# A change to a kernel

A Trainium2 kernel in Tile. Each change is traced through the code before it is run; then its result is given, and at the end why.

## The inputs

From the reference program:

~~~python
D_MODEL = 2048
BATCH = 1
SEQ = 512
DEPTH = 1
CTX_LEN = 256
GRID_W = 64
HEAD_DIM = 128
ATT_W = (3 * D_MODEL) // 4
N_Q_HEADS = ATT_W // HEAD_DIM
N_KV_HEADS = 4
Q_PER_KV = N_Q_HEADS // N_KV_HEADS
KV_W = N_KV_HEADS * HEAD_DIM
FNET_W = D_MODEL // 4
N_FNET_GROUPS = 4
FNET_GROUP = FNET_W // N_FNET_GROUPS
ROPE_THETA = 10000.0
ROPE_AXIS_DIM = HEAD_DIM // 2
ROPE_NFREQ = ROPE_AXIS_DIM // 2
Q_BLOCK = 128
EPS = 1e-6
OFF_Q = 0
OFF_K = OFF_Q + ATT_W
OFF_V = OFF_K + KV_W
OFF_ZA = OFF_V + KV_W
OFF_UB = OFF_ZA + ATT_W
OFF_ZB = OFF_UB + FNET_W
OFF_GA = OFF_ZB + FNET_W
OFF_GB = OFF_GA + D_MODEL
IN_W = OFF_GB + D_MODEL
R_ZA = 0
R_UB = OFF_UB - OFF_ZA
R_ZB = OFF_ZB - OFF_ZA
R_GA = OFF_GA - OFF_ZA
R_GB = OFF_GB - OFF_ZA
kernel_name = "hybrid_gqa_fnet_gated_dit_block"
_drawn_inputs = setup_inputs
def setup_inputs(seed: int = 0) -> dict:
    key = jax.random.key(seed)
    ks = jax.random.split(key, 16)
    f32 = jnp.float32
    nrm = lambda k, shape, s: jax.random.normal(k, shape, f32) * s
    return {
        "x": nrm(ks[0], (BATCH, SEQ, D_MODEL), 1.0),
        "c": nrm(ks[1], (BATCH, D_MODEL), 1.0),
        "ctx": nrm(ks[2], (BATCH, CTX_LEN, D_MODEL), 1.0),
        "c_ctx": nrm(ks[3], (D_MODEL,), 1.0),
        "w_ada": nrm(ks[4], (DEPTH, D_MODEL, 3 * D_MODEL), D_MODEL ** -0.5),
        "b_ada": nrm(ks[5], (DEPTH, 3 * D_MODEL), 0.01),
        "norm_g": 1.0 + nrm(ks[6], (DEPTH, D_MODEL), 0.01),
        "w_in": nrm(ks[7], (DEPTH, D_MODEL, IN_W), D_MODEL ** -0.5),
        "q_norm_g": 1.0 + nrm(ks[8], (DEPTH, HEAD_DIM), 0.01),
        "k_norm_g": 1.0 + nrm(ks[9], (DEPTH, HEAD_DIM), 0.01),
        "w_proj_a": nrm(ks[10], (DEPTH, ATT_W, D_MODEL), ATT_W ** -0.5),
        "w_proj_b": nrm(ks[11], (DEPTH, FNET_W, D_MODEL), FNET_W ** -0.5),
        "w_out": nrm(ks[12], (DEPTH, D_MODEL, D_MODEL), D_MODEL ** -0.5),
        "final_g": 1.0 + nrm(ks[13], (D_MODEL,), 0.01),
    }
def setup_inputs(seed=0):
    import zlib
    import numpy as np
    out = dict(_drawn_inputs(seed))
    spreads = {}
    factors = {'ctx': 5.043,
     'b_ada': 8.0,
     'norm_g': 8.0,
     'q_norm_g': 8.0,
     'k_norm_g': 8.0,
     'final_g': 5.567}
    for name, (base, spread) in spreads.items():
        noise = np.random.default_rng([zlib.crc32(name.encode()), seed]).standard_normal(out[name].shape)
        drawn = base * np.exp(spread * noise) if base else spread * noise
        out[name] = __import__('jax').numpy.asarray(drawn.astype(out[name].dtype))
    for name, factor in factors.items():
        out[name] = (out[name] * factor).astype(out[name].dtype)
    return out
~~~

## The kernel

This version passes the check below. Parts that the changes do not touch are left out, as marked.

~~~python
from contextlib import ExitStack, nullcontext
import numpy as np
import concourse.bass as bass
import concourse.tile as tile
from concourse import mybir
from concourse._compat import with_exitstack
from concourse.masks import make_identity
F32 = mybir.dt.float32
F32R = mybir.dt.float32r
ACT = mybir.ActivationFunctionType
ALU = mybir.AluOpType
AX = mybir.AxisListType
PSUM = bass.MemoryType.PSUM
DRAM = bass.MemoryType.DRAM
P = 128
D = 2048
T = 512
C = 256
KK = D // P
HD = 128
NH = 12
NKV = 4
GQ = NH // NKV
NKEY = T + C
KT = NKEY // P
EPS = 1e-6
GRID = 64
THETA = 10000.0
# ... lines 29 to 35 stand in the diff
         + [(10, 2, 0, 4), (10, 2, 4, 2), (12, 2, 0, 4), (10, 2, 6, 2), (14, 2, 0, 4)] + [(12, 4, t, 2) for t in (4, 6)])
TURNS = {0: (0, 4, 1, 5, 2, 6, 3, 7), RAWS - 1: (0, 4, 1, 5, 2, 3, 6, 7)}
RAW = 4
HL, MORE_HL = 3, 2
FORMS = ("Z5", "S2", "S3", "S4")
CHAIN = ((0, 0), (0, 1), (1, 1), (1, 0))
PRODUCTS = (("P1", "A11", 0, "a"), ("Q5", "Z5", 1, "b"), ("P2", "A12", ((1, 0),), "a"), ("Q6", "S2", 2, "b"),
            ("P7", "S3", ((0, 0),), "c"), ("Q3", "S4", ((1, 1),), "b"), ("Q4", "A22", 3, "c"))
ONE_GROUP = ("P1", "Q5", "P2", "Q6", "P7", "Q3", "Q4")
OUT_GROUP = ("P1", "P2", "Q5", "Q6", "P7", "Q3", "Q4")
# ... lines 46 to 71 left out
def between(g, name, pc):
    f, ready = {"P1": ("Z5", True), "Q5": ("S3", True), "P2": ("S2", pc > 1), "Q6": ("S4", False),
                "P7": ("S4", True)}.get(name, (None, True))
    return [(f, pc % 2, ready)] if f and g == 0 and (pc > 1 or name == "P2") else []
XCH = [(0, 2), (2, 2), (4, 3), (7, 3), (10, 3), (13, 3)]
def start_pieces():
    off, r = 0, []
    for p in STEPS:
        cols = p[1] * p[3] * P
        r.append((off, cols) + p)
# ... lines 82 to 84 left out
def block_kernel(ctx, tc, xT, ctx_rows, ctx_toks, x, c_row, w_ss, w_gate, vecs, qkg, rope, dft_c, dft_s,
# ... lines 86 to 88 left out
    def region(name, side="left", **kw):
        st = ExitStack()
        return st, st.enter_context(tc.tile_pool(name=name, bufs=1, side=side, **kw))
# ... lines 92 to 106 left out
    b_d = dsc.tile([2, P, 2, T], F32, name="b_d")
    g_d = dsc.tile([2, 2, 4, P, 1024], F32, name="g_d")
    yb_d = dsc.tile([2, 4, P, 1024], F32, name="yb_d")
    pss, ps = region("ps", None, space=PSUM)
# ... lines 111 to 115 left out
    def slot(pool, shape, dt=F32):
        n = turns[pool] = turns.get(pool, -1) + 1
# ... lines 118 to 126 left out
    def split_from(src, hi, lo):
        first = nc.scalar.activation(hi, src, ACT.Copy)
        return first, nc.vector.tensor_tensor(lo, src, hi.bitcast(F32), op=ALU.subtract)
    todo, ahead = [], []
    chain, left = [], [0] * 4
    raw_pools, hl_pools = [(wp, RAW, "raw", RAW)], [wp] * HL
    class Piece:
        def __init__(self, key, parts, cols, n, kind="wp", stage=None, pc=0, nxt=None, dst=None, off=False):
            self.key, self.parts, self.cols, self.n, self.kind = key, parts, cols, n, kind
            self.stage, self.pc, self.nxt, self.dst = stage, pc, nxt, dst
            self.raws, self.out, self.aside, self.off = [], None, False, off
    def stream(key, src, *a, **k):
        todo.append(Piece(key, src if isinstance(src, list) else [src], *a, **k))
    def start_load():
        e = todo[0]
        if callable(e):
            if e():
                todo.pop(0)
                return True
            return False
        used = [p for a in ahead for p, _ in a.raws]
        free = [p for p in raw_pools for _ in range(p[1] - used.count(p))]
        if len(e.parts) > len(free) or e.stage == 0 and (not chain or left[e.pc]):
            return False
        todo.pop(0)
        for p, src in zip(free, e.parts):
            raw = p[0].tile([P, 1024], F32, tag=p[2], bufs=p[3], name=uid("wr"))[:, : e.cols]
            asked[0] = asks[0].dma_start(raw if len(src.shape) == 2 else raw.rearrange("p (i j c) -> p i j c", i=4, j=2), src)
            e.raws.append((p, raw))
# ... lines 156 to 158 left out
        ahead.append(e)
        return True
    may, asks, asked = [0], [nc.sync], [None]
    def load_more():
        while todo and len(ahead) < 8 and may[0] and start_load():
# ... lines 164 to 171 left out
    def hl_tiles():
        hl_pools.append(hl_pools.pop(0))
# ... lines 174 to 181 left out
    def split_piece(e):
        if e.out is not None or e.kind == "raw":
            return
        raws = [r for _, r in e.raws]
        src = raws.pop(0) if e.stage is None else chain[e.pc]
        for r in raws:
            nc.vector.tensor_tensor(src, src, r, op=ALU.add)
        if e.off:
            with ExitStack() as line:
                if e.key[1] in DIFF_IN_LINE:
                    line.enter_context(tc.issue_after(split_of[-2][1].ins))
                nc.vector.tensor_tensor(src, chain[e.pc], src, op=ALU.subtract)
        hi, lo = e.dst() if e.dst else hl_tiles()
        if isinstance(hi, Halves):
            for k in range(2):
                last_split.append(split_from(src[:, 512 * k : 512 * k + 512].rearrange("p (a c) -> p a c", a=2),
                                             hi.parts[k], lo.parts[k]))
        else:
            hi, lo = hi[:, : e.cols], lo[:, : e.cols]
            with ExitStack() as line:
                if in_line:
                    for i in last_split[-1]:
                        line.enter_context(tc.issue_after(i.ins))
                last_split.append(split_from(src, hi, lo))
        split_of.append(last_split[-1])
        if e.nxt is not None:
            nc.gpsimd.dma_start(chain[e.pc], e.nxt, accum_op=ALU.add)
        if e.stage == 3:
            left[e.pc] = 0
        r = lambda t: t if isinstance(t, Halves) else t.rearrange("p (n m) -> p n m", n=e.n)
        e.out = (r(hi), r(lo))
    def get(key):
        load_more()
        turn = [e for e in ahead if not e.aside]
        assert turn[0].key == key, (turn[0].key, key)
        for e in turn[: min(look[0], len(hl_pools))]:
            if e is turn[0] or e.key[0] != "V":
                split_piece(e)
        load_more()
        e = turn[0]
        ahead.remove(e)
        free.extend(p[0::2] for p, _ in e.raws if p in retired)
        return e.raws[0][1] if e.kind == "raw" else e.out
    def get_aside(key):
        while not any(e.key == key for e in ahead):
            assert start_load(), key
        e = next(e for e in ahead if e.key == key)
        ahead.remove(e)
        free.extend(p[0::2] for p, _ in e.raws if p in retired)
        load_more()
        return e.raws[0][1]
# ... lines 233 to 235 left out
    def take(shape, dt=F32, pool=None):
        p = next((p for p in free if p[0] is pool), free[0])
# ... lines 238 to 241 left out
    def give(*ts):
        free.extend(home.pop(id(t))[0] for t in ts)
    def mm3(o, ah, al, bh, bl, start, stop, cont=False):
        nc.tensor.matmul(o, ah, bh, start=start, stop=False, skip_group_check=cont)
        nc.tensor.matmul(o, ah, bl, start=False, stop=False, skip_group_check=cont)
        nc.tensor.matmul(o, al, bh, start=False, stop=stop, skip_group_check=cont)
# ... lines 248 to 256 left out
    nc.sync.dma_start(small, vecs)
    cvt, bada, ng = small[:, : 2 * KK], small[:, 2 * KK : 5 * KK], small[:, 5 * KK :]
    bsc1 = const.tile([P, KK], F32, name="bsc1")
    nc.vector.tensor_scalar(bsc1, bada[:, KK : 2 * KK], 1.0, None, op0=ALU.add)
    shift = const.tile([P, KK, 2], F32, name="shift")
    gain = const.tile([P, KK, 2], F32, name="gain")
    gcol = const.tile([P, KK], F32, name="gcol")
    gparts = const.tile([P, 2 * KK], F32, name="gparts")
    pairs = []
# ... lines 266 to 275 stand in the diff
        new = [take((1024,), F32R) for _ in range(2)]
        kept.setdefault(key, []).extend(new)
        return new
    class BranchWeights:
        def __init__(self, n):
            self.chunks = A_CHUNKS[n]
        def __getitem__(self, i):
            return w_pab[self.chunks[i[1]], 3 * i[0] + i[2]]
    def stream_product(name, g, w, by_dve, pieces=4):
        what = next(p[2] for p in PRODUCTS if p[0] == name)
        for pc in range(pieces):
            key = (name, g, pc)
            part = lambda i: w[CHAIN[i][0], CHAIN[i][1], pc]
            r = (pc + CHAIN_FROM.get(g, 0)) % 4
            if isinstance(what, tuple) and name == "P7" and g >= BRANCH_A:
                stream(key, [p7_d[g - BRANCH_A, pc]], 1024, 2, pc=r)
            elif isinstance(what, tuple):
                off = name == "P7"
                stream(key, [w[a, b, pc] for a, b in what], 1024, 2, pc=r, nxt=part(3) if off else None, off=off)
            else:
                stream(key, [part(what)] if what in by_dve else [], 1024, 2, stage=what, pc=r,
# ... lines 297 to 299 left out
    def stream_keys(g):
        stream(("K", g), flat(k_d[g]), NKEY, KT, "raw")
        stream(("V", g), flat(v_d[g]), NKEY, KT, dst=lambda: tiles(g))
# ... lines 303 to 306 left out
    for g in range(LAST + 1):
        for name in ONE_GROUP:
            if (g, name) == (LAST, "Q4"):
                stream_keys(0)
            if g == KV:
                f = CTX_FORMS.index(next(f for n, f, _, _ in PRODUCTS if n == name))
                stream(("cf", name), cf_d[:, :, f].rearrange("i p j c -> p i j c"), 1024, 8, dst=ctx_tiles)
            stream_product(name, g, w_g[g], BY_DVE_GATES)
            for pc in range(4):
                p = context_piece(g, name, pc)
                if p:
                    src, cols = (ctx_toks[p[1]], 1024) if p[0] == "cn" else (ctx_rows[p[1]], 4 * C)
                    stream(p, src, cols, 1, "raw")
                    todo.insert(len(todo) - 4 + pc, todo.pop())
            for pc in range(4):
                if (g, name, pc) in GATE_AT:
                    q = GATE_AT[g, name, pc]
                    stream(("gate", q), w_gate[q], 1024, 1, "raw")
                    e = todo.pop()
                    at = next(i for i, x in enumerate(todo) if x.key == (name, g, pc))
                    todo.insert(at + 1, e)
    for i in range(2):
        stream(("b", i), flat(b_d[i]), 1024, 2, dst=lambda: tiles("b"))
    q = NGATE
    for n, j in enumerate(CHUNKS):
        for pc in BRANCH_B:
            stream(("pab", j, pc), w_pab[j, pc], 1024, 2)
        for keys in (False, True):
            while q < 2 * KK and (GATE_STEPS[q - NGATE] < 12 * n + 9 or keys and n + 1 == NKV):
                stream(("gate", q), w_gate[q], 1024, 1, "raw")
# ... lines 337 to 339 left out
                stream_keys(n + 1)
    for n in range(2):
        for name in BRANCH_GROUP:
            stream_product(name, BRANCH_A + n, BranchWeights(n), (), 3)
    for name in OUT_GROUP:
        stream_product(name, 8, w_o[1], BY_DVE_OUT)
    for name in ONE_GROUP:
        stream_product(name, 9, w_o[0], BY_DVE_OUT)
    pst, ppool = region("part", "right")
# ... lines 349 to 355 stand in the diff
        with ExitStack() as line:
            if last_load[0] is not None and q is nc.sync:
                line.enter_context(tc.issue_after(last_load[0]))
            ins = q.dma_start(*a).ins
        if q is nc.sync:
            last_load[0] = ins
    def load_x(n):
        a, n = XCH[n]
        ask(nc.sync, xt[:, a : a + n, :], xT[:, a : a + n, :])
    def load_start():
# ... lines 366 to 369 left out
        last_load[0] = asked[0].ins
    def wada_load(kb):
        r = []
        for h in range(2):
            r.append(pap.tile([P, 8, 256], F32, tag="wada", bufs=4, name=uid("wa")))
# ... lines 375 to 378 left out
    for _ in range(2):
# ... lines 380 to 382 left out
    load_x(1)
    c2 = pap.tile([P, KK, 32], F32, name="c2")
    nc.vector.memset(c2, 0.0)
    rt = pap.tile([P, 1], F32, name="rt")
    ce = pap.tile([P, 2 * KK], F32, name="ce")
    with tc.issue_after(nc.scalar.activation(ce, cvt, ACT.Exp, scale=-1.0).ins):
        nc.scalar.activation(rt, ones[:, 0:1], ACT.Sqrt)
    nc.vector.tensor_scalar(ce, ce, 1.0, None, op0=ALU.add)
    nc.vector.reciprocal(ce, ce)
# ... lines 392 to 404 stand in the diff
    sq = [hm_tile([P, 2, T], F32, name=uid("sq")) for _ in range(KK // 2)]
    total = sq[0][:, 0, :]
    def squares(a, n):
        for q in range(a, a + n):
            v = sq[q // 2][:, q % 2, :]
            nc.scalar.activation(v, xt[:, q, :], ACT.Square)
            if q:
                nc.vector.tensor_tensor(total, total, v, op=ALU.add)
    two = [ps.tile([P, 512], F32, tag="b2", bufs=2, name=uid("pd")) for _ in range(2)]
    wacc = two[1][:, 256:]
    def warm(n):
        for _ in range(n):
            nc.tensor.matmul(wacc, ones, pick[:, 0:2, :].rearrange("p t c -> p (t c)"), start=True, stop=True)
    def matvec(kb, h):
        acc, w = two[kb % 2][:, :256], wada[kb][h]
        for k in range(8):
            j, n = k % 4, 8 * h + k
            nc.tensor.matmul(acc[32 * j : 32 * j + 32], c2[:, n, :], w[:, k, :], start=n < 4, stop=n >= KK - 4)
    o_of, sp_of = {}, {}
    def modulate(kb):
        for h in range(2):
            matvec(kb, h)
        o = o_of[kb] = pap.tile([P, 256], F32, tag="ada_o", bufs=2, name=uid("ado"))
        wada.pop(kb)
        return nc.scalar.copy(o, two[kb % 2][:, :256])
# ... lines 430 to 432 left out
    def columns(kb):
        sp = two[kb % 2][:, 256:]
        turned(sp, o_of.pop(kb))
        r = pap.tile([P, 2, 2], F32, tag="ada_r", bufs=2, name=uid("adr"))
        nc.vector.tensor_reduce(r, sp.rearrange("p (h g r) -> p h r g", h=2, g=4)[:, :, 0:2, :], axis=AX.X, op=ALU.add)
        nc.vector.tensor_scalar(gain[:, kb, :], r[:, 1, :], bsc1[:, kb : kb + 1], ng[:, kb : kb + 1],
                                op0=ALU.add, op1=ALU.mult)
        last = nc.vector.tensor_scalar(shift[:, kb, :], r[:, 0, :], bada[:, kb : kb + 1], None, op0=ALU.add)
        if kb < RAWS:
            nc.scalar.copy(sf[:, kb, 0:1], shift[:, kb, 0:1])
        return last
    start_raw = {}
    def shift_sums(kb):
        w, cacc = [t[:, i : i + 256] for t, n in start_raw.pop(kb) for i in range(0, n, 256)], two[kb % 2][:, 256:]
        for j in range(4):
            nc.tensor.matmul(cacc[32 * j : 32 * j + 32], sf[:, kb, :], w[j], start=True, stop=True)
        if kb == 0:
            nc.scalar.copy(csum, cacc)
        else:
            nc.vector.tensor_tensor(csum, cacc, csum, op=ALU.add)
    def shift_columns():
        sp = two[(RAWS - 1) % 2][:, 256:]
        turned(sp, csum)
        nc.scalar.copy(corr.rearrange("p (j i) -> p i j", j=4), sp.rearrange("p (i j r) -> p i j r", i=2, j=4)[:, :, :, 0])
    norm_acc = []
    def norm_sum():
        acc = bank3()
        norm_acc.append(acc)
        nc.tensor.matmul(acc, ones, total, start=True, stop=True)
        for t in range(4):
            k = slice(32 * t, 32 * t + 32)
            nc.scalar.activation(root[k], acc[k, t * P : t * P + P], ACT.Sqrt, bias=eps_t[k, 0:1], scale=1.0 / D)
        nc.vector.reciprocal(root, root)
    def norm_spread():
        acc = norm_acc[0]
        for t in range(4):
            nc.tensor.matmul(acc[:, t * P : t * P + P], pick[:, t, :], root, start=True, stop=True)
        return nc.scalar.copy(rx, acc)
    def rows_of(kb):
        if kb % 2 == 0:
            pairs.append([hm_tile([P, 2, T], F32R, name=uid(n)) for n in ("hh", "hl")])
# ... lines 474 to 479 left out
    def make_h(kb):
        if kb >= RAWS and hhi[kb] is None:
            rows_of(kb)
        v = xt[:, kb, :]
        nc.vector.scalar_tensor_tensor(v, v, gain[:, kb, 0:1], rx, op0=ALU.mult, op1=ALU.mult)
        act = nc.scalar.activation(hhi[kb], v, ACT.Identity, bias=shift[:, kb, 0:1])
        return nc.vector.scalar_tensor_tensor(hlo[kb], v, shift[:, kb, 0:1], hhi[kb].bitcast(F32),
                                              op0=ALU.add, op1=ALU.subtract), act
    def form_row(j):
        a, b = xt[:, j, :], xt[:, j + 8, :]
        h, i = divmod(j, 4)
        d = pap.tile([P, 1], F32, tag="d", bufs=2, name=uid("d"))
# ... lines 492 to 503 stand in the diff
        sums_u = [bank() for _ in range(4)]
        for p in start_pieces():
            kb, nk, t, nt = p[2:]
            if (kb, t) == (KK - 4, 4):
                yield 0
            raw = ahead[0].raws
            wh, wl = get(("start", p))
            if kb < RAWS:
                start_raw.setdefault(kb, []).append((raw[0][1], nt * P))
# ... lines 513 to 515 left out
            elif nt == 8:
                order = [order[i] for i in TURNS.get(kb, TURNS[0])]
            for tile in order:
                for i, k in tile:
                    whole_sum = t + i < 4
                    if not whole_sum and k == 0:
                        acc = bank3()
                    elif whole_sum:
                        acc = sums_u[t + i]
                    c = slice(P * i, P * i + P)
                    mm3(acc, wh[:, k, c], wl[:, k, c], hhi[kb + k], hlo[kb + k],
                        k == 0 and (not whole_sum or kb in (0, RAWS)), k == nk - 1, cont=whole_sum and kb not in (0, RAWS))
                if k == nk - 1 and (not whole_sum or kb + nk in (RAWS, KK)):
                    keep(t + i, acc, kb, nk)
                yield 3
    work = start_work()
    def some(n):
        for _ in range(n):
            next(work)
    def behind(ins):
        line = ExitStack()
# ... lines 537 to 544 stand in the diff
            load_more()
        may[0] = 0
    with tc.manual_schedule(engines={mybir.EngineType.PE}):
        warm(7)
        ins = modulate(0)
        with behind((ins, columns(0))):
            split_next()
        warm(5)
        ins = make_raw(0)
        with behind(ins):
            for _ in range(2):
                split_next()
            squares(*XCH[0])
        for kb in range(RAWS):
            if kb + 2 == RAWS:
                load_x(RAWS)
            wada[kb + 2] = wada_load(kb + 2)
            if kb + 2 < RAWS:
                load_x(kb + 2)
            some(5 if kb == 0 else 2)
            if kb == RAWS - 1:
                norm_sum()
            shift_sums(kb)
            copied = modulate(kb + 1)
            some(1 if kb == 0 else 2)
            with behind((copied, columns(kb + 1))):
                if kb:
                    split_next()
            if kb + 1 < RAWS:
# ... lines 574 to 591 stand in the diff
        ins = make_h(RAWS)
# ... lines 593 to 598 stand in the diff
        some(2)
        with behind((columns(6),)):
            spread_rows(6, 7)
        some(1)
        modulate(7)
# ... lines 604 to 615 stand in the diff
                    split_next()
                if kb == 6:
                    spread_rows(0, 1, 2, 3)
                for k in (kb, kb + 1):
                    if k >= 8:
                        form_row(k - 8)
                    if k - 6 < RAWS:
                        make_h(k - 6)
                if kb == KK - 2:
                    split_next()
                    split_next()
            ask_more(ins[1], 8)
            for k in (kb + 2, kb + 3):
                if k < KK:
                    wada[k] = wada_load(k)
            if kb == 6:
                some(8)
                for k in (8, 9):
                    modulate(k)
                    some(1)
                    columns(k)
# ... lines 637 to 642 stand in the diff
                modulate(kb + 3)
                some(1 if kb == 8 else 2)
                columns(kb + 2)
# ... lines 646 to 678 stand in the diff
    def channels(g):
        ah = fnp.tile([P, 4, 256], F32R, tag="ah", bufs=2, name=uid("ah"))
        al = fnp.tile([P, 4, 256], F32R, tag="al", bufs=2, name=uid("al"))
        for m2 in range(2):
            acc = bank()
            for i in range(2):
                mt = 2 * m2 + i
                s = slice(mt * P, (mt + 1) * P)
                mm3(acc[:, 256 * i : 256 * i + 256], uh[:, g, s], ul[:, g, s], fch[:, 0, :], fch[:, 1, :], True, True)
            split_from(acc.rearrange("p (i n) -> p i n", i=2), ah[:, 2 * m2 : 2 * m2 + 2, :], al[:, 2 * m2 : 2 * m2 + 2, :])
        AH[g] = ah, al
    def positions(g):
        ah, al = AH.pop(g)
        acc = bank()
        for e in range(2):
            o = acc[:, 256 * e : 256 * e + 256]
            n = slice(256 * e, 256 * e + 256)
# ... lines 696 to 702 stand in the diff
                                       alt(part[:, 4 + g, :]), op0=ALU.mult, op1=ALU.mult)
    def gate_b(g):
        z = part[:, 4 + g, :]
        e = fnp.tile([P, T], F32, tag="sil", bufs=1, name=uid("e"))
        nc.scalar.activation(e, z, ACT.Sigmoid)
        nc.vector.tensor_tensor(z, z, e, op=ALU.mult)
    channels(0)
    channels(1)
    for g in range(4):
# ... lines 712 to 715 left out
    ordered.close()
    fn.close()
    for i in range(2):
        nc.gpsimd.dma_start(b_d[i], part[:, 4 + 2 * i : 6 + 2 * i, :])
    pst.close()
    pss.close()
# ... lines 722 to 724 left out
    evs, evp = region("evp", "right", reuse_waits="tile")
    new_ev = lambda: evp.tile([P, 2, 512], F32, tag="ev", bufs=4, name=uid("ev"))
    qzs, qzp = region("qzp", "right", reuse_waits="tile")
    pgs, psp = region("psp", None, space=PSUM, reuse_waits="tile")
# ... lines 729 to 731 left out
    def make_form(f, h):
        whole[f, h] = src = whole.pop(("S3" if f == "S2" else "S2", h))
# ... lines 734 to 742 left out
    def split_form(src):
        pair_of = []
        for _ in range(2):
            i = turn_fm[0] % KK if turn_fm[0] < KK else (2, 3, 0, 1)[turn_fm[0] % 4]
            turn_fm[0] += 1
            pair_of.append(slot_tile((fms[i], f"s{i}"), (4, 256), F32R))
        hi, lo = pair_of
        split_from(src, hi, lo)
# ... lines 751 to 766 left out
    def after(n, f):
        later.append((tick[0] + n, f))
    def job():
        tick[0] += 1
        due = next((x for x in later if x[0] <= tick[0]), None)
# ... lines 772 to 774 left out
        elif jobs:
            jobs.pop(0)()
    class Banks:
        def __init__(self):
            self.b = [pair("x") for _ in range(2)]
        def __getitem__(self, i):
            return self.b[i[1]][i[0], 0, i[2]]
    class Group:
        def __init__(self, g, forms, new, done, tags, last=None, pieces=4):
            self.g, self.forms, self.new, self.done, self.tags, self.last = g, forms, new, done, tags, last
            self.acc, self.V, self.more, self.pieces = {}, None, None, pieces
        def mm(self, a, form, j, t, w, start, stop, cont=False):
            s = slice(t * P, (t + 1) * P)
            ah, al = self.forms[form][j]
            mm3(a[:, t, :], ah[:, s], al[:, s], w[0][:, j % 2, :], w[1][:, j % 2, :],
                start, stop, cont)
        def run(self, name):
            for _ in self.steps(name):
                pass
        def steps(self, name):
            form, which = next((f, c) for n, f, _, c in PRODUCTS if n == name)
            if name == "Q3" and self.g >= BRANCH_A:
                which = "d"
            start = which not in self.acc
            if start:
                self.acc[which] = Banks() if self.last and which == "c" else pair(self.tags[which])
            a = self.acc[which]
# ... lines 802 to 806 left out
            for pc in range(self.pieces):
                w = get((name, self.g, pc))
# ... lines 809 to 823 left out
                if p:
                    (context_squares if p[0] == "cn" else context_row)(p[1], get(p))
                q = None if self.last else GATE_AT.get((self.g, name, pc))
                if q is not None:
                    use_gate(q, get(("gate", q)), last_split[-1][1])
# ... lines 829 to 839 left out
            elif name == "Q6":
# ... lines 841 to 843 left out
                if self.g >= BRANCH_A:
                    sub(self.X, self.V, self.acc["c"])
# ... lines 846 to 871 left out
        def finish(self, a, form):
            w = []
            for t in range(2):
                for j in range(8):
                    if len(w) <= j // 2:
                        w.append(get(("Q4", self.g, j // 2)))
# ... lines 878 to 881 left out
    def gate_done(half, c, v, t):
        t = new_ev() if t is None else t
# ... lines 884 to 938 left out
    class Context:
        def __init__(self):
            self.acc, self.e = pair("y"), flat(new_ev())
# ... lines 942 to 944 left out
        def begin(self, name):
            self.f = get(("cf", name))
            if name == "Q5":
                nc.sync.dma_start(self.K.rearrange("p (h d) -> p h d", h=4), qkg[:, 2:3, :].broadcast_to([P, 4, HD]))
        def products(self, name, which, pc, w, start):
            a = self.acc[:, 1 if which == "b" else 0, :]
            for k in range(2):
                j = 2 * pc + k
                fh, fl = (f.parts[j // 4][:, j % 4 // 2, P * (j % 2) : P * (j % 2) + P] for f in self.f)
                mm3(a, fh, fl, w[0][:, k, :], w[1][:, k, :], start and pc == 0 and k == 0, pc == 3 and k == 1,
                    cont=not start)
        def end(self, name, which):
            a = self.acc[:, 1 if which == "b" else 0, :]
# ... lines 958 to 990 left out
    def context_squares(i, raw):
        nc.scalar.activation(raw, raw, ACT.Square, accum_out=sums[:, i : i + 1])
    def context_norm():
# ... lines 994 to 996 left out
        with tc.issue_after(last_split[-1][1].ins):
            for b in range(2):
                nc.vector.tensor_scalar(diag[:, b, :], ident, ss[:, b : b + 1], None, op0=ALU.mult)
    def context_spread():
        acc = pair("y")[:, 0, :C]
        for b in range(2):
            nc.tensor.matmul(acc[:, b * P : b * P + P], ones, diag[:, b, :], start=True, stop=True)
        nc.scalar.copy(crs, acc)
    def context_row(i, raw):
        t, raw, line = cparts, raw.rearrange("p (b s c) -> p b s c", b=4, s=2), last_split[-1][1].ins
        a11, a21, a12, a22, s3, s2, s4 = (t[:, f] for f in range(7))
        for j in range(2):
            for q in range(2):
                kb = 2 * i + j + 8 * q
                with tc.issue_after(line):
                    nc.vector.scalar_tensor_tensor(t[:, 2 * q : 2 * q + 2, j, :], raw[:, 2 * q + j], gain[:, kb, 1:2],
# ... lines 1013 to 1033 left out
    def use_gate(q, w, line):
        with tc.issue_after(line.ins):
# ... lines 1036 to 1045 left out
    def get_keys(g):
        raw = get(("K", g))
        tk = next_wide() if g else flat(pair("x"))
        for t in range(KT):
            nc.tensor.transpose(tk[:, t * P : (t + 1) * P], raw[:, t * P : (t + 1) * P], ident)
        keys = tiles(g)
        split_from(tk[:, :NKEY], *(w[:, :NKEY] for w in keys))
        kv[g] = tuple(keys) + get(("V", g))
    def turn_queries(h, tq):
        for t in range(4):
            nc.tensor.transpose(tq[:, t * P : (t + 1) * P], qz[h][:, 0, t, :], ident)
        qs[h] = take((2, T), F32R)
        split_from(tq, qs[h][:, 0, :], qs[h][:, 1, :])
    load_rotations(qkg[:, 0:2, :])
    for g, kind in enumerate(KINDS):
        if g == 3:
            jobs += [lambda: None] * 12 + [context_norm, lambda: None, lambda: None, context_spread]
        elif g == KV:
            while jobs:
                job()
            assert not any(p[2] == "raw1" for e in ahead for p, _ in e.raws)
        elif g == KV + 1:
            qzs.close()
            gvs, gvp = region("gvp", "right", reuse_waits="tile")
            hl_pools += range(MORE_HL)
        group = Group(g, forms, new_ev, {"qz": qz_done, "kv": kv_done, "gate": gate_done}[kind], {"a": "x", "b": "y", "c": "x"})
        if g == KV:
            group.more = Context()
        for name in ONE_GROUP:
            if (g, name) in ((0, "Q4"), (KV + 1, "P1")):
                assert not any(p[2] == "raw0" for e in ahead for p, _ in e.raws)
# ... lines 1077 to 1079 left out
            if (g, name) == (0, "P7"):
                raw_pools.remove((rp, 1, "raw0", 1))
            if (g, name) == (0, "Q5"):
                hl_pools += range(MORE_HL)
            elif (g, name) == (0, "P2"):
                with tc.issue_after(last_split[-1][1].ins):
# ... lines 1086 to 1088 left out
            elif (g, name) == (KV, "Q5"):
                with tc.issue_after(last_split[-1][1].ins):
                    rotations(1.0)
            elif (g, name) == (KV - 1, "Q3"):
                raw_pools.remove((rp, 1, "raw1", 1))
                hl_pools[:] = [p for p in hl_pools if not isinstance(p, int)]
            elif (g, name) == (KV + 1, "Q6"):
                raw_pools += [(rp, 1, "raw1", 1), (gvp, 2, "raw", 2)]
            elif (g, name) == (LAST, "P7"):
                raw_pools.remove((gvp, 2, "raw", 2))
# ... lines 1099 to 1102 left out
            elif (g, name) == (LAST, "Q4"):
                hl_pools[:] = [p for p in hl_pools if not isinstance(p, int)]
                get_keys(0)
                jobs.append(lambda: turn_queries(0, pair("y")[:, 0, :]))
            group.run(name)
    gvs.close()
    evs.close()
    free += [(hm, f"s{(9 + i) % KK}") for i in range(KK)]
    ats_, atp = region("atp", "right", reuse_waits="tile")
    pgs.close()
# ... lines 1113 to 1118 left out
    assert not any(p[0] is gvp for e in ahead for p, _ in e.raws)
    todo_gb, gb = [(j, h) for j in CHUNKS for h in range(2)], {}
    left[:] = [1] * 4
    def load_gb():
        if todo_gb:
            j, h = todo_gb.pop(0)
# ... lines 1125 to 1127 left out
    def filler():
        bsl = []
        for i in range(2):
            hi, lo = get(("b", i))
            bsl += [(hi[:, n, :], lo[:, n, :]) for n in range(2)]
        load_gb()
        for j in CHUNKS:
            w = [get(("pab", j, pc)) for pc in BRANCH_B]
            for t in range(4):
# ... lines 1137 to 1139 left out
                acc = fill_acc
                s = slice(t * P, t * P + P)
                for k in range(4):
                    hi, lo = bsl[k]
                    mm3(acc, hi[:, s], lo[:, s], w[k // 2][0][:, k % 2, :], w[k // 2][1][:, k % 2, :], k == 0, k == 3)
                    if k < 3:
                        yield
                nc.vector.tensor_tensor(y[:, t % 2, :], acc, y[:, t % 2, :], op=ALU.mult)
# ... lines 1148 to 1155 left out
        give(*kept.pop("b"))
    fl = filler()
    def fill(n):
        for _ in range(n):
            next(fl, None)
# ... lines 1161 to 1165 left out
    def scores(i):
# ... lines 1167 to 1171 left out
        m = 512 if sc is not wide[1] else 256
        for a, b in ((0, m), (m, NKEY)):
            mm3(sc[:, a:b], qh, ql, kh[:, a:b], kl[:, a:b], True, True)
# ... lines 1175 to 1178 left out
        if t == 3:
            give(qs.pop(h))
# ... lines 1181 to 1186 left out
    def turn(i):
        p = probs.pop(i)
# ... lines 1189 to 1194 left out
        split_from(tp[:, :NKEY].rearrange("p (k q) -> p k q", k=KT), *(w[:, :, c] for w in pts[i // 2]))
        give(p)
    def values(half):
        h, second = divmod(half, 2)
        vh, vl = kv[h // GQ][2:]
        pth, ptl = pts.pop(half)
        av = b1()
        for k in range(KT):
            mm3(av[:, :256], vh[:, k, :], vl[:, k, :], pth[:, k, :], ptl[:, k, :], k == 0, k == KT - 1)
        for t in range(2):
            nc.tensor.transpose(av[:, 256 + t * P : 256 + (t + 1) * P], qz[h][:, 1, 2 * second + t, :], ident)
        if second:
            give(qz.pop(h))
            if h % GQ == GQ - 1:
                give(*kept.pop(h // GQ))
        pc, k = divmod(h, 2)
        if k == 0 and not second:
            AT[pc] = take((2, T))
# ... lines 1213 to 1216 left out
        if pc < 3:
            if not second:
# ... lines 1219 to 1221 left out
                split_from(at, A1[pc][:, 0, k, :], A1[pc][:, 1, k, :])
# ... lines 1223 to 1227 left out
        if pc not in A2 and (second or h == NH - 1):
            A2[pc] = [take((2, T), F32R) for _ in range(2)]
            bheld["A12", pc - 3] = A2[pc]
        if h == NH - 1:
            split_from(at, *(w[:, k, c] for w in A2[pc]))
        elif second:
            split_from(AT[pc][:, k, :], *(w[:, k, :] for w in A2[pc]))
# ... lines 1235 to 1240 left out
    def branch_form(name, q, src):
        t = take((2, 2, 256), F32R)
        bheld[name, q] = [t]
        split_from(src, t[:, 0], t[:, 1])
# ... lines 1245 to 1262 left out
    ga, merged, raws = {}, {}, {}
# ... lines 1264 to 1268 left out
    def branch_done(n, half, c, v, t):
        j = A_CHUNKS[n][c]
        t = take((2, 512)) if t is None else t
        w = ga.pop((half, j))
# ... lines 1273 to 1287 left out
    def turn_merged(j, half):
        m, tp = merged.pop((j, half)), pair(6)
# ... lines 1290 to 1294 left out
        raws.setdefault(j, [None, None])[half] = r = take((4, 256))
        nc.scalar.copy(r.rearrange("p (b k) c -> p b (k c)", b=2), tp)
    def weight_sum(n):
# ... lines 1298 to 1301 left out
        summed.append((t, lambda: nc.gpsimd.dma_start(t, part(2), accum_op=ALU.add),
                       lambda: nc.gpsimd.dma_start(p7_d[i, pc], t)))
    summed = []
    more_raw = [(p, 1, t, 1) for p, t in (free.pop(), free.pop())]
    raw_pools += more_raw
# ... lines 1307 to 1309 left out
    for i in range(NSTEP + 3):
# ... lines 1311 to 1331 left out
        if 13 <= i < 31:
# ... lines 1333 to 1337 left out
            if step == 2:
                give(summed.pop()[0])
        if i == 3:
            with tc.issue_after(maxima[0].ins), tc.issue_after(maxima[1].ins):
# ... lines 1342 to 1344 left out
        if i == 33:
            for p in more_raw:
                raw_pools.remove(p)
                retired.append(p)
                if not any(r is p for a in ahead for r, _ in a.raws):
                    free.append(p[0::2])
        if i in GATE_STEPS:
            n = NGATE + GATE_STEPS.index(i)
            use_gate(n, get_aside(("gate", n)), maxima[0])
            if n == 2 * KK - 1:
                raw_pools.append((rp, 1, "raw0", 1))
        for q, name in {43: [(0, "Z5"), (0, "S3")], 44: [(0, "S2")], 45: [(0, "S4")], 47: [(1, "Z5")], 48: [(1, "S3")],
                        49: [(1, "S2"), (1, "S4")]}.get(i, ()):
            branch_forms(q, name)
        if i == NSTEP - 1:
            a_groups.append(a_group(0))
            first = a_groups[0].steps("P1")
        if NSTEP > i - 2 >= NSTEP - 3:
            next(first)
            next(first)
    ats_.close()
# ... lines 1366 to 1372 left out
    def form(name, h):
        (a11, a21), (a12, a22) = raws[h], raws.get(h + 2, (None, None))
# ... lines 1375 to 1390 left out
        split_from(src, hi, lo)
# ... lines 1392 to 1403 left out
    for _ in first:
        pass
    a_groups.append(a_group(1))
    for n, group in enumerate(a_groups):
        for name in BRANCH_GROUP[1 - n :]:
# ... lines 1409 to 1428 left out
            if n:
                for f in A_FORM[name]:
                    for q in range(3):
                        give(*bheld.pop((f, q), ()))
# ... lines 1433 to 1440 left out
    def finish_chunk(half, j):
        t = o[half, j]
        with tc.issue_after(last_split[-1][0].ins), tc.issue_after(last_split[-1][1].ins):
# ... lines 1444 to 1451 left out
    def out_done(half, j, v, t):
        if (half, j) == (0, 1):
# ... lines 1454 to 1457 left out
            with tc.manual_schedule(engines={mybir.EngineType.DVE, mybir.EngineType.Activation}):
# ... lines 1459 to 1463 left out
                r[0].root()
# ... lines 1465 to 1470 left out
                r[1].root()
# ... lines 1472 to 1479 left out
        t = new_o() if t is None else t
# ... lines 1481 to 1486 left out
    class Rms:
# ... lines 1488 to 1496 left out
        def scale_part(self, j, parts):
            v, r = o[self.t // 2, j][:, self.t % 2, :], self.r[:, 1:2]
            for c, _ in parts:
                nc.scalar.mul(v[:, c], v[:, c], r)
                nc.sync.dma_start(out[self.t * P : (self.t + 1) * P, 512 * j + c.start : 512 * j + c.stop], v[:, c])
        def root(self):
# ... lines 1503 to 1514 left out
    def last(Y, a, t):
# ... lines 1516 to 1520 left out
        with tc.manual_schedule(engines={mybir.EngineType.DVE, mybir.EngineType.Activation}):
# ... lines 1522 to 1528 left out
            else:
                r.add()
                r.root()
# ... lines 1532 to 1539 left out
    def free_form(name):
        for h in range(2):
            give(*held.pop((name, h)))
    last_y[:] = [1, 1]
    more = (free.pop(0), free.pop(0))
    hl_pools.append(more)
# ... lines 1546 to 1549 left out
    for name in ONE_GROUP:
# ... lines 1551 to 1555 left out
        if name in ("P7", "Q3"):
            in_line.append(True)
            hl_pools.insert(0, (free.pop(0), free.pop(0)))
            look[0] += 1
        last_group.run(name)
        free_form(next(f for n, f, _, _ in PRODUCTS if n == name))
# ... lines 1562 to 1565 left out
def _constants():
    pos = np.arange(T)
# ... lines 1568 to 1572 left out
    cos = np.stack([cos, cos], axis=2).reshape(T, HD)
    sin = np.stack([-sin, sin], axis=2).reshape(T, HD)
# ... lines 1575 to 1577 left out
    f = np.concatenate([np.arange(0, T, 2), np.arange(1, T, 2)])
    a = 2 * np.pi * (np.outer(np.arange(T // 2), f) % T) / T
    dft_s = np.stack([np.cos(a), np.sin(a)]).reshape(2, 2, P, T).transpose(2, 0, 1, 3).reshape(P, 2, 2 * T).astype(np.float32)
    return np.ascontiguousarray(rope), np.ascontiguousarray(dft_c), np.ascontiguousarray(dft_s)
def _layout(x, c, ctx, c_ctx, w_ada, b_ada, norm_g, w_in, q_norm_g, k_norm_g, w_proj_a, w_proj_b, w_out, final_g):
# ... lines 1583 to 1585 left out
    col = lambda v: np.asarray(v).reshape(KK, P).T
    rope, dft_c, dft_s = _constants()
    d = {}
    d["xT"] = A(x.T.reshape(KK, P, T).transpose(1, 0, 2))
    d["ctx_rows"] = A(ctx.T.reshape(2, 4, 2, P, C).transpose(1, 3, 0, 2, 4).reshape(4, P, 4 * C))
# ... lines 1591 to 1602 left out
    d["rope"], d["dft_c"], d["dft_s"] = rope, dft_c, dft_s
    w3 = w_in.reshape(KK, P, IN_W)
    cols = lambda kb, nk, o, n: w3[kb : kb + nk, :, o : o + n].transpose(1, 0, 2)
    d["w_start"] = A(np.concatenate(
        [np.concatenate([cols(kb, nk, o, P) for o in START[t : t + nt]], axis=2).reshape(-1)
         for _, _, kb, nk, t, nt in start_pieces()]))
# ... lines 1609 to 1619 left out
def kernel(**inputs):
# ... lines 1621 to 1624 left out
    aps = {k: nc.dram_tensor(f"in_{k}", v.shape, mybir.dt.from_np(v.dtype), kind="ExternalInput").ap()
           for k, v in arrays.items()}
    out = nc.dram_tensor("out_y", (T, D), F32, kind="ExternalOutput").ap()
# ... lines 1628 to 1630 left out
    return r.results[0]["out_y"].reshape(1, T, D)
~~~

## The check

Each version is built for the chip and then run in the instruction-level simulator with its race detector on. The run must end, and the outputs must be finite and agree with the reference within bounds. A version can fail by a data race, a semaphore race, a deadlock, NaN or inf, wrong values, a read of memory that it has not written, or a refusal by the build. The simulator fills memory that was never written with NaN and refuses most reads of bytes that still belong to an earlier tile. Tile gives a tile its slot at its first write; tiles of one tag take their slots in the order in which the code first writes them, while other ready work may be reordered; a deadlock over slots is found when the kernel is built. The race detector takes semaphore waits and drains, with what follows from them, as order. Queue order serves between TensorE's matmuls and transposes, except in the row-tile case below; on another engine it does not order a compute instruction's write after an earlier compute instruction's read, whatever the distance. It also counts as data races, when nothing orders them, two engines on one PSUM bank and 32-partition quadrant, reads included; two matmuls from different row tiles of one tiling mode into one bank and quadrant; and two Pool instructions in which different Q7 cores both read or both write the same 16 partitions, the cores being counted from each operand's start partition. A wait on an engine's compute instruction covers its earlier compute instructions. Most reads of SBUF or PSUM bytes last written under another tensor's name are refused, padding included.

## Change 1, to the kernel above

~~~diff
--- before.py
+++ after.py
@@ -29,7 +29,6 @@
 O_Q, O_K, O_V, O_ZA, O_UB, O_ZB, O_GA, O_GB, IN_W = 0, 1536, 2048, 2560, 4096, 4608, 5120, 7168, 9216
 START = [O_UB + P * i for i in range(4)] + [O_ZB + P * i for i in range(4)]
 NS = len(START)
-MORE_RAW = 8
 RAWS = 5
 STEPS = ([(0, 1, 0, 2), (0, 1, 2, 6)] + [(k, 1, 0, 8) for k in range(1, 6)]
          + [(k, 2, t, 4) for k in range(6, 10, 2) for t in (0, 4)]
@@ -266,10 +265,11 @@
     hhi = [None] * KK
     hlo = [None] * KK
     for p in start_pieces():
-        if p[2:5:2] == (KK - 4, 4):
-            for q in range(2):
-                stream(("dfts", q), dft_s[:, q], 1024, 2, "raw")
+        if p[2:5:2] == (KK - 4, 0):
+            stream(("dfts", 0), dft_s[:, 0], 1024, 2, "raw")
             stream(("dftc", 0), dft_c, 256, 1, "raw")
+        elif p[2:5:2] == (KK - 4, 4):
+            stream(("dfts", 1), dft_s[:, 1], 1024, 2, "raw")
         stream(("start", p), w_start[p[0] : p[0] + P * p[1]].rearrange("(p c) -> p c", p=P), p[1], p[2 + 1])
     kept = {}
     def tiles(key):
@@ -349,7 +349,6 @@
     part = ppool.tile([P, NS, T], F32, name="part")
     pt = lambda i: part[:, i, :]
     pa, pap = region("pa", "right")
-    mr, mrp = region("mr")
     xt = pap.tile([P, KK, T], F32, name="xt")
     last_load = [None]
     def ask(q, *a):
@@ -392,13 +391,14 @@
     nc.vector.tensor_tensor(c2[:, :, 0:2].rearrange("p k j -> p j k"),
                             cvt.rearrange("p (j k) -> p j k", j=2),
                             ce.rearrange("p (j k) -> p j k", j=2), op=ALU.mult)
-    csum = pap.tile([P, 256], F32, name="csum")
     sf = pap.tile([P, RAWS, 32], F32, name="sf")
     nc.vector.memset(sf, 0.0)
     corr = ppool.tile([P, NS], F32, name="corr")
+    fch = ppool.tile([P, 2, 256], F32R, name="fch")
+    fsq = [ppool.tile([P, 2, 2, T], F32R, name="fsq0")]
     rx = pap.tile([P, T], F32, name="rx")
     t = hm_tile([P, 2, T], F32, name=uid("nm"))
-    pick, root = t[:, 0, :].rearrange("p (t c) -> p t c", t=4), t[:, 1, :P]
+    pick, root, csum = t[:, 0, :].rearrange("p (t c) -> p t c", t=4), t[:, 1, :P], t[:, 1, 256:]
     nc.gpsimd.memset(pick, 0.0)
     for t in range(4):
         nc.gpsimd.memset(pick[32 * t : 32 * t + 1, t, :], 1.0)
@@ -492,12 +492,13 @@
         nc.vector.tensor_tensor(d, shift[:, j, 0:1], shift[:, j + 8, 0:1], op=ALU.subtract)
         nc.vector.tensor_tensor(whole["S3", h][:, i, :], a[:, :256], a[:, 256:], op=ALU.subtract)
         nc.vector.scalar_tensor_tensor(whole["Z5", h][:, i, :], a[:, 256:], d, b[:, 256:], op0=ALU.add, op1=ALU.subtract)
+    finals = []
     def keep(t, acc, kb, nk):
         dst = pt(t)
         if kb == 0 or t < 4 and kb < RAWS:
             nc.scalar.copy(dst, acc)
         elif kb + nk == KK:
-            nc.vector.scalar_tensor_tensor(dst, acc, corr[:, t : t + 1], dst, op0=ALU.add, op1=ALU.add)
+            finals.append(nc.vector.scalar_tensor_tensor(dst, acc, corr[:, t : t + 1], dst, op0=ALU.add, op1=ALU.add))
         else:
             nc.vector.tensor_tensor(dst, acc, dst, op=ALU.add)
     def start_work():
@@ -537,8 +538,13 @@
         for i in ins:
             line.enter_context(tc.issue_after(i.ins))
         return line
+    def split_table(q):
+        split_from(get(("dfts", q)).rearrange("p (m n) -> p m n", m=2), fsq[q][:, 0], fsq[q][:, 1])
     def split_next():
-        split_piece(next(e for e in ahead if e.out is None and e.kind != "raw"))
+        e = next(e for e in ahead if e.out is None and e.kind != "raw")
+        split_piece(e)
+        if e.key[1][2] >= RAWS:
+            e.raws = []
     def ask_more(act, n):
         may[0] = n
         with tc.issue_after(act.ins):
@@ -574,18 +580,16 @@
                 ins = make_raw(kb + 1)
                 some(2 if kb == 0 else 4)
                 with behind(ins):
-                    squares(*XCH[kb + 1])
-                    if kb + 2 == RAWS:
-                        squares(*XCH[RAWS])
+                    for i in ((1, 2), (3,), (4, 5), ())[kb]:
+                        squares(*XCH[i])
             else:
                 some(1)
-                act = norm_spread()
+                norm_spread()
                 some(3)
-            if kb + 2 <= RAWS:
+            for _ in range(1 if kb + 2 <= RAWS else 2):
                 load_start()
         shift_columns()
         asks[0] = nc.scalar
-        ask_more(act, 2)
         def spread_rows(*ts):
             for t in ts:
                 nc.vector.tensor_tensor(pt(t), pt(t), rx, op=ALU.mult)
@@ -593,6 +597,7 @@
         with behind(ins):
             spread_rows(4, 5)
             split_next()
+        ask_more(ins[1], 2)
         wada[7] = wada_load(7)
         some(2)
         modulate(6)
@@ -604,12 +609,9 @@
         some(1)
         columns(7)
         some(2)
-        ask_more(ins[1], 2)
         for kb in range(6, KK, 2):
             ins = make_h(kb), make_h(kb + 1)
             ins = ins[0] + ins[1]
-            if kb == MORE_RAW:
-                raw_pools.insert(0, (mrp, 2, "raw", 2))
             with behind(ins):
                 if kb < KK - 2:
                     split_next()
@@ -637,6 +639,19 @@
                     some(1)
             elif kb == KK - 2:
                 some(8)
+            elif kb == 10:
+                some(4)
+                modulate(12)
+                some(2)
+                columns(12)
+                some(2)
+                modulate(13)
+                some(1)
+                columns(13)
+                some(1)
+                with behind(ins):
+                    split_table(0)
+                    split_from(get(("dftc", 0)), fch[:, 0, :], fch[:, 1, :])
             else:
                 some(8 if kb == 8 else 4)
                 modulate(kb + 2)
@@ -646,33 +661,31 @@
                 columns(kb + 3)
                 some(3 if kb == 8 else 4)
             ask_more(ins[1], 8)
-    raw_pools.pop(0)
     may[0], asks[0], look[0] = 1 << 30, nc.sync, 4
     while next(work):
         pass
     pa.close()
-    mr.close()
     rp = ctx.enter_context(tc.tile_pool(name="rp", bufs=1, reuse_waits="tile"))
     chain += [rp.tile([P, 1024], F32, name=f"R{pc}") for pc in range(4)]
     raw_pools += [(rp, 1, f"raw{i}", 1) for i in range(2)]
     fn, fnp = region("fn")
     uh = fnp.tile([P, 4, T], F32R, name="uh")
     ul = fnp.tile([P, 4, T], F32R, name="ul")
-    fch = fnp.tile([P, 2, 256], F32R, name="fch")
-    fsq = fnp.tile([P, 2, 2, 2, T], F32R, name="fsq")
+    fsq.append(fnp.tile([P, 2, 2, T], F32R, name="fsq1"))
+    split_table(1)
     def halves(g):
         u2 = fnp.tile([P, T], F32, tag="u2", bufs=2, name=uid("u2"))
         nc.vector.tensor_tensor(u2[:, :256], part[:, g, :256], part[:, g, 256:], op=ALU.add)
         nc.vector.tensor_tensor(u2[:, 256:], part[:, g, :256], part[:, g, 256:], op=ALU.subtract)
         split_from(u2, uh[:, g, :], ul[:, g, :])
-    for q in range(2):
-        split_from(get(("dfts", q)).rearrange("p (m n) -> p m n", m=2), fsq[:, 0, q], fsq[:, 1, q])
-    raw = get(("dftc", 0))
-    split_from(raw, fch[:, 0, :], fch[:, 1, :])
-    for g in range(4):
-        halves(g)
     ordered = ExitStack()
     ordered.enter_context(tc.manual_schedule(engines={mybir.EngineType.PE}))
+    for n in range(4):
+        next(work)
+        if n < 2:
+            with behind((finals[-1],)):
+                halves(2 * n)
+                halves(2 * n + 1)
     for _ in work:
         pass
     AH = {}
@@ -696,7 +709,7 @@
             for a in range(2):
                 c = slice(128 * a, 128 * a + 128)
                 for r in range(2):
-                    mm3(o, ah[:, 2 * e + r, c], al[:, 2 * e + r, c], fsq[:, 0, a, r, n], fsq[:, 1, a, r, n],
+                    mm3(o, ah[:, 2 * e + r, c], al[:, 2 * e + r, c], fsq[a][:, 0, r, n], fsq[a][:, 1, r, n],
                         a == 0 and r == 0, a == 1 and r == 1)
         alt = lambda v: v.rearrange("p (s e) -> p e s", e=2)
         nc.vector.scalar_tensor_tensor(alt(part[:, 4 + g, :]), acc.rearrange("p (e s) -> p e s", e=2), 1.0 / 256.0,
~~~

### Trace

1. The hunks, in the diff's order.
- `MORE_RAW` is deleted.
- Stream order: `("dfts", 0)` and `dftc` now stand before piece (12,2,0,4); `("dfts", 1)` stays before (12,4,4,2).
- Region `mr` is deleted.
- `csum` becomes `t[:, 1, 256:]` of the `nm` tile; `fch` and `fsq0` move into `ppool`.
- `keep` records its last adds in `finals`.
- New `split_table`; `split_next` sets `e.raws = []` for pieces with kb >= 5.
- The `squares` schedule changes; two `load_start()` calls at kb=4; `ask_more(act, 2)` goes.
- `ask_more(ins[1], 2)` moves up, before `wada_load(7)`.
- The `mrp` raw slots are no longer inserted.
- New branch `kb == 10` with `split_table(0)` and the `dftc` split.
- `raw_pools.pop(0)` and `mr.close()` go; `fsq1` is split in `fnp`; `halves` moves behind `finals[-1]`.
- `positions` indexes `fsq[a][:, 0, r, n]`.

2. `csum` view. The tile is [P,2,512]: `root` holds columns 0:128 of plane 1, `csum` 256:512, `pick` plane 0. They are disjoint. `shift_sums(0)` writes `csum` with `nc.scalar.copy(csum, cacc)` before the adds and before `turned(sp, csum)`.

3. Squares. kb runs 0..3 in that branch. `XCH` indices 1,2 / 3 / 4,5 / none, with `XCH[0]` earlier, cover rows 0..15 once, in rising order. Are the loads traced first? `load_x(1)` is early, `load_x(2)` comes at kb=0, `load_x(3)` at kb=1, `load_x(4)` at kb=2. At kb=2, `kb + 2 == RAWS` is 4 == 5, false; `load_x(RAWS)` is traced only at the top of kb=3. Yet the tuple at kb=2 is (4, 5), so `squares(*XCH[5])` = `squares(13, 3)` is traced at kb=2.

4. Following that. `squares(13, 3)` runs `nc.scalar.activation(v, xt[:, q, :], ACT.Square)` for q = 13, 14, 15. The only printed load of these rows is `ask(nc.sync, xt[:, 13:16, :], ...)` in `load_x(5)`. In the old code `squares(*XCH[RAWS])` sat under `kb + 2 == RAWS`, that is kb=3, after the load in the same trip. Now the reader is traced one trip before the writer. Tile tracks dependencies from the access history, so the read has no earlier writer to wait on, and the load becomes a write after read that waits for the squares. Lines 379 to 382 are left out: a two-trip loop before `load_x(1)`. The printed `load_x(RAWS)` at kb=3 is unchanged in the passing code and fits its old reader.

5. Correction check on the tuple. `((1, 2), (3,), (4, 5), ())[kb]`: kb=0 gives (1,2), kb=1 gives (3,), kb=2 gives (4,5), kb=3 gives (). So step 3 holds: index 5 falls at kb=2. The load condition `if kb + 2 == RAWS: load_x(RAWS)` with `RAWS = 5` holds at kb=3 only. Index 4 is safe: `if kb + 2 < RAWS: load_x(kb + 2)` at kb=2 loads `XCH[4]` before the squares of that trip. The diff does not touch the `load_x` lines. Rows 13..15 of `xt` are therefore read unwritten.

6. What those bytes are. `xt` is a fresh tile of region `pa`, written in part by the earlier loads, so it owns its slot; rows 13..15 (3 × 2048 bytes per partition) hold the simulator's NaN fill. The read is a read of memory never written. If the simulator lets it go, `total` takes NaN through `tensor_tensor(total, total, v, op=ALU.add)`, then `root`, `rx`, every `make_h` row and the output. The order is fixed by the trace, on every schedule.

7. Step count of the generator. Each piece yields once per element of `order`; the line that builds `order` is left out. The old branch at kb=10 ran some(4), 2, an unseen count, 4; the new one runs 4+2+2+1+1 = 10. With kb=8 at 8+1+?+3 and kb=12 at 4+2+?+4, the unseen count decides equality, and it is not printed. The final `while next(work)` drains up to `yield 0` in any case.

8. Key order. Queue: ..., (10,2,0,4), (10,2,4,2), dfts0, dftc, (12,2,0,4), (10,2,6,2), (14,2,0,4), dfts1, (12,4,4,2), (12,4,6,2). `split_table(0)` needs (10,2,4,2) already taken by `get` and (12,2,0,4) not yet; otherwise `assert turn[0].key == key` fires. That depends on the yield counts of step 7, which cannot be formed. `split_table(1)` follows `yield 0`, which stands before the `get` of (12,4,4,2); dfts1 is then the head of the queue, so that assertion holds.

9. Raw slots. Only `(wp, RAW, "raw", RAW)` remains, four slots. `e.raws = []` frees a slot in the count once `split_piece` has traced the reads of the raw tile. `start_raw` uses `raw[0][1]` only for `kb < RAWS`, and those pieces keep their list. Removing `raw_pools.pop(0)` matches the removed insert, leaving the `wp` entry. A `get` of a raw piece followed at once by `split_from` frees the slot by ScalarE and VectorE work; the waits on reuse come from Tile's release of the tag.

10. `halves` placement. It reads `part[:, g]` for g = 0..3. These get their final `keep` in piece (14,2,0,4), where `kb + nk == KK`, traced before `yield 0`. `finals` is thus non-empty at n=0. `behind` adds only issue edges on VectorE. The tail pieces write `pt(4..7)`, other columns of `part`.

11. Tables. `fsq[q][:, 0]` is [P,2,512], matching the raw piece viewed as `p m n` with m=2. The old `fsq[:, 0, a, r, n]` equals the new `fsq[a][:, 0, r, n]`. `fch` is written at kb=10, before `channels`. Space: `ppool` gains 2 KiB + 8 KiB per partition, `mr` loses 8 KiB and `csum` 1 KiB, a net 1 KiB in the first phase; the total cannot be formed from the printed lines.

12. Weighing. One fault is certain on every schedule: `squares(13, 3)` traced at kb=2, ahead of `load_x(5)` at kb=3, reads unwritten rows of `xt`. The build-time assertion of step 8 and the space of step 11 are possible but not shown. The forecast is a failure at that read of never-written memory, with NaN in the norm as the runner-up form.

Verdict before the run: it reads memory that it has not written, or goes out of bounds (chance of passing: 7 in 100).

### Result

The version read memory that it had not written, or went out of bounds.

~~~text
RuntimeError: Attempt to read data for sbuf tensor xt_111 (id: 21) accessed memory that's uninitialized
~~~

## Trying a fix

Steps 3 to 6 found this fault. The message names `xt_111`, the tile `xt`; the uninitialized bytes are rows 13 to 15. A repair must trace `load_x(RAWS)` before their squares; moving index 5 to the kb=3 tuple does so and leaves the load order untouched.

~~~diff
--- before.py
+++ after.py
@@ -581,5 +581,5 @@
                 some(2 if kb == 0 else 4)
                 with behind(ins):
-                    for i in ((1, 2), (3,), (4, 5), ())[kb]:
+                    for i in ((1, 2), (3,), (4,), (5,))[kb]:
                         squares(*XCH[i])
             else:
~~~

Every square now follows its load: indices 2, 3, 4 and 5 are loaded at the tops of trips 0 to 3, and `norm_sum` still comes later, at kb=4. The patch adds no tile. What it may uncover is the rest of the change: the key order at `split_table(0)`, the second `load_start()`, the raw slots and the SBUF total rest partly on left-out lines. The new kb=10 branch keeps the old count of 10 steps, so a pass is likelier than not. Chance of passing: 73 in 100.

The patched version passed the check.

The run confirms that all squares now follow their loads; it tested the hunks only together, so none alone is proven. The patched version was not run on a chip. The patch cures the fault: traced after `load_x(RAWS)`, the squares of index 5 now have a writer to wait on, and Tile makes them wait for that load. It gives up the earlier place of the squares for index 5, which return to kb=3 as before the change. Tracing `load_x(RAWS)` before the squares of kb=2 would be another place to mend, but it was not tried.

## Why change 1 failed

The rule comes from the code and from how Tile orders work: dependencies follow trace order, so a read traced before its DMA has no writer to wait on, and the DMA is ordered after that read. The kernel before the change had the same load line; `if kb + 2 == RAWS: squares(*XCH[RAWS])` later in that same trip protected it. A chip would be harmed too (not run): stale SBUF bytes would enter `total`, then `root` and `rx`.

The trace in hindsight. Steps 3 to 5 decided it. Step 7 is false where it speaks of an unseen count: the old branch is printed whole, `columns(kb + 3)` follows `columns(kb + 2)` directly, and at kb=10 it ran 4+2+4 = 10 steps, the same as the new branch's 10. Step 4 is wrong about the gap: line 379, `for _ in range(2):`, is printed, and only lines 380 to 382 are left out. Neither error touched the verdict. Step 4 also rested on the left-out body of that loop not loading rows 13 to 15; the refusal, and the pass once only the tuple was changed, bear this out.

Steps 7 and 8 rested on the unprinted `order` line and yield counts, and step 11 on a space total that could not be formed. The failing version was built and the patched version passes with those lines unchanged, so the doubts over the key-order assertion and the space are closed. The result also settles step 6: the simulator refuses the read before any NaN spreads.

To carry over. When a change reschedules chunked reads across loop trips, as with `squares(*XCH[i])`, write down for each chunk the trip in which its load is traced and check that the read comes after it in trace order.
